# A change to a kernel

A Trainium2 kernel in Tile for eight cores. Each change is traced through the code before it is run; then its result is given, and at the end why.

## The inputs

From the reference program:

~~~python
D_MODEL = 1024
BATCH = 1
SEQ = 512
DEPTH = 1
HEAD_DIM = 64
A_Q_HEADS = 6
A_KV_HEADS = 2
A_GROUPS = A_Q_HEADS // A_KV_HEADS
B_Q_HEADS = 6
B_KV_HEADS = 2
B_GROUPS = B_Q_HEADS // B_KV_HEADS
M_HEADS = 4
N_MEM = 256
GRID_W = 64
Q_BLOCK = 128
WINDOW = 128
ROPE_THETA = 10000.0
N_BRANCHES = 3
N_EXPERTS = 32
TOP_K = 4
D_EXPERT = D_MODEL
SWIGLU_ALPHA = 1.702
SWIGLU_LIMIT = 7.0
MOE_BLOCK = 128
EPS = 1e-6
A_Q = A_Q_HEADS * HEAD_DIM
A_KV = A_KV_HEADS * HEAD_DIM
B_Q = B_Q_HEADS * HEAD_DIM
B_KV = B_KV_HEADS * HEAD_DIM
M_Q = M_HEADS * HEAD_DIM
GATE_W = N_BRANCHES * D_MODEL
IN_WIDTH = A_Q + 2 * A_KV + B_Q + 2 * B_KV + M_Q + GATE_W
kernel_name = "hybrid_gated_gqa_window_memory_moe_encoder"
_drawn_inputs = setup_float32
def setup_float32(seed: int = 0) -> dict:
    key = jax.random.key(0)
    ks = jax.random.split(key, 24)
    f32 = jnp.float32
    w = lambda k, shape, fan_in: jax.random.normal(k, shape, f32) * fan_in ** -0.5
    gain = lambda k, shape: 1.0 + 0.02 * jax.random.normal(k, shape, f32)
    small = lambda k, shape, sc: sc * jax.random.normal(k, shape, f32)
    L = DEPTH
    return {
        "x": jax.random.normal(ks[0], (BATCH, SEQ, D_MODEL), f32),
        "mem": jax.random.normal(ks[1], (BATCH, N_MEM, D_MODEL), f32),
        "norm_mix": gain(ks[2], (L, D_MODEL)),
        "w_in": w(ks[3], (L, D_MODEL, IN_WIDTH), D_MODEL),
        "q_norm_a": gain(ks[4], (L, HEAD_DIM)),
        "k_norm_a": gain(ks[5], (L, HEAD_DIM)),
        "sink_b": small(ks[6], (L, B_Q_HEADS), 0.5),
        "norm_mem": gain(ks[7], (L, D_MODEL)),
        "w_mem_kv": w(ks[8], (L, D_MODEL, 2 * M_Q), D_MODEL),
        "w_branch_a": w(ks[9], (L, A_Q, D_MODEL), A_Q),
        "w_branch_b": w(ks[10], (L, B_Q, D_MODEL), B_Q),
        "w_branch_m": w(ks[11], (L, M_Q, D_MODEL), M_Q),
        "w_out": w(ks[12], (L, D_MODEL, D_MODEL), D_MODEL),
        "norm_ffn": gain(ks[13], (L, D_MODEL)),
        "w_router": w(ks[14], (L, D_MODEL, N_EXPERTS), D_MODEL),
        "b_router": small(ks[15], (L, N_EXPERTS), 0.01),
        "w_gate_up": w(ks[16], (L, N_EXPERTS, D_MODEL, 2 * D_EXPERT), D_MODEL),
        "b_gate_up": small(ks[17], (L, N_EXPERTS, 2 * D_EXPERT), 0.02),
        "w_down": w(ks[18], (L, N_EXPERTS, D_EXPERT, D_MODEL), D_EXPERT),
        "b_down": small(ks[19], (L, N_EXPERTS, D_MODEL), 0.02),
        "norm_final": gain(ks[20], (D_MODEL,)),
    }
def setup_float32(seed=0):
    import zlib
    import numpy as np
    out = dict(_drawn_inputs(seed))
    spreads = {}
    factors = {'norm_mix': 3.018,
     'q_norm_a': 6.422,
     'k_norm_a': 7.023,
     'sink_b': 61.576,
     'norm_mem': 5.471,
     'b_gate_up': 18.361,
     'b_down': 21.312,
     'norm_final': 8.678,
     'norm_ffn': 4.428,
     'b_router': 6.634}
    for name, (base, spread) in spreads.items():
        noise = np.random.default_rng([zlib.crc32(name.encode()), seed]).standard_normal(out[name].shape)
        drawn = base * np.exp(spread * noise) if base else spread * noise
        out[name] = __import__('jax').numpy.asarray(drawn.astype(out[name].dtype))
    for name, factor in factors.items():
        out[name] = (out[name] * factor).astype(out[name].dtype)
    return out
def setup_inputs():
    return {k: jnp.asarray(v).astype(jnp.bfloat16) for k, v in setup_float32(0).items()}
~~~

## The kernel

This version passes the check below. Parts that the changes do not touch are left out, as marked.

~~~python
import numpy as np
import ml_dtypes
import concourse.bass as bass
from concourse import mybir
BF = mybir.dt.bfloat16
H16 = mybir.dt.float16
F32 = mybir.dt.float32
AF = mybir.ActivationFunctionType
OP = mybir.AluOpType
AX = mybir.AxisListType
GROUPS = [list(range(8))]
EPS = 1e-6
C = 104
# ... lines 14 to 22 left out
def _tables():
    s = np.arange(512)
    rows, cols = s // 64, s % 64
    def tab(pos, d):
        inv = np.float32(10000.0) ** (-np.arange(0, d, 2, dtype=np.float32) / np.float32(d))
        ang = pos.astype(np.float32)[:, None] * inv[None, :].astype(np.float32)
        c, sn = np.cos(ang), np.sin(ang)
        return np.concatenate([c, c], 1), np.concatenate([-sn, sn], 1)
    ca1, sa1 = tab(rows, 32)
    ca2, sa2 = tab(cols, 32)
    ca, sa = np.concatenate([ca1, ca2], 1), np.concatenate([sa1, sa2], 1)
    cb, sb = tab(s, 64)
    a = np.concatenate([ca, sa], 1).reshape(8, 64, 128)
    b = np.concatenate([cb, sb], 1).reshape(8, 64, 128)
    rope = np.concatenate([a, b], 1).astype(np.float32)
    win = np.where(np.abs(s[:, None] - s[None, :]) <= 128, 0.0, -240000.0)
    win = win.astype(ml_dtypes.bfloat16).reshape(8, 64, 512)
    p = np.arange(128)
    ident = np.eye(128, dtype=np.float32)
    sel = np.zeros((128, 3, 6), np.float32)
    hi = p // 64
    for q in range(128):
        sel[q, 0, 0 + hi[q]] = 1
        sel[q, 1, 3 + hi[q]] = 1
        sel[q, 2, 2 + 3 * hi[q]] = 1
    tri = np.zeros((128, 128), np.float32)
    tri[:64] = (p[:64, None] < (p[None, :] % 64))
    iota = np.tile(np.arange(128, dtype=np.float32), (128, 1))
# ... lines 51 to 61 stand in the diff
    x = ins["x"][0]
    w_in = ins["w_in"][0]
    pid_sp = nc.sync.partition_id()
    pid_dve = nc.vector.partition_id()
    def order(b, a, sync=False):
        cls = mybir.DependencyClass.Sync if sync else mybir.DependencyClass.NoSync
        raw = lambda v: v if isinstance(v, mybir.Instruction) else v.ins
        tc.add_manual_dep(raw(b), raw(a).name,
                          mybir.DependencyInfo(cls, mybir.DependencyReason.DATA), reason="order")
    def last_ins():
        return nc.cur_bb.bb.instructions[-1]
    bulk_log = []
    DEPTH = 4
    def bulk(out, in_, free=False):
        ins_ = nc.sync.dma_start(out=out, in_=in_)
        if not free and len(bulk_log) >= DEPTH:
            order(ins_, bulk_log[-DEPTH], sync=True)
        bulk_log.append(ins_)
        return ins_
    with tc.sbuf_pool(name="wp", bufs=10) as wp, tc.sbuf_pool(name="cst", bufs=1) as cp, \
            tc.psum_pool(name="ps", bufs=8) as pp:
        ta_cm = tc.sbuf_pool(name="ta", bufs=1)
        tp = ta_cm.__enter__()
        ap = tp
        def bank(shape, dt=F32):
            return pp.tile(shape, dt, name="bk", tag="bk")
        def wtile():
            return wp.tile([128, 4096], BF, name="w", tag="w")
        warm = cp.tile([128, 1], F32, name="warm")
# ... lines 91 to 104 stand in the diff
            for b in range(2):
                nc.sync.dma_start(out=wkv[:, k4 * 4:k4 * 4 + 4, b * 256:(b + 1) * 256],
                                  in_=w_in[k4 * 512:(k4 + 1) * 512, 384 + b * 640:640 + b * 640]
# ... lines 108 to 152 stand in the diff
        wo = [wtile() for _ in range(2)]
        for j in range(4):
            bulk(wo[j // 2][:, (j % 2) * 2048:(j % 2 + 1) * 2048].rearrange("p (k c) -> p k c", k=2),
                 ins["w_out"][0][j * 256:(j + 1) * 256, :].rearrange("(k p) c -> p k c", p=128))
        gffn = cp.tile([128, 512], BF, name="gffn")
        gfin = cp.tile([128, 512], BF, name="gfin")
        for t, v in ((gffn, ins["norm_ffn"][0]), (gfin, ins["norm_final"])):
            for h in range(2):
                nc.sync.dma_start(out=t[h * 64:(h + 1) * 64, :],
                                  in_=v[h * 512:(h + 1) * 512].unsqueeze(0).broadcast_to([64, 512]))
        br = cp.tile([128, 32], BF, name="br")
        nc.sync.dma_start(out=br[:], in_=ins["b_router"][0].unsqueeze(0).broadcast_to([128, 32]))
        bgr = cp.tile([64, 128], BF, name="bgr")
        nc.sync.dma_start(out=bgr[:], in_=ins["b_gate_up"][0].rearrange("e (c f) -> (e c) f", f=128))
        ys = cp.tile([128, 4, 1024], H16, name="ys", tag="big8", bufs=4)
        nc.gpsimd.dma_start(out=ys[C:C + 1].rearrange("p e c -> p (e c)"),
                            in_=ins["b_down"][0].rearrange("(o e) c -> o (e c)", o=1))
        def load_gu(e, q):
            t = wtile()
            src = ins["w_gate_up"][0, e].rearrange("(k p) c -> p k c", p=128)
            for hh in range(4):
                bulk(t[:, hh * 1024:(hh + 1) * 1024].rearrange("p (k c) -> p k c", k=2),
                     src[:, hh * 2:(hh + 1) * 2, q * 512:(q + 1) * 512])
            return t[:].rearrange("p (k c) -> p k c", k=8)
        def load_dn(e, q):
            t = wtile()
            src = ins["w_down"][0, e].rearrange("(k p) c -> p k c", p=128)
            for hh in range(4):
                bulk(t[:, hh * 1024:(hh + 1) * 1024].rearrange("p (k c) -> p k c", k=1),
                     src[:, q * 4 + hh:q * 4 + hh + 1, :])
            return t[:].rearrange("p (k c) -> p k c", k=4)
# ... lines 184 to 205 stand in the diff
            for _ in range(n):
                nc.tensor.matmul(bw[:], src[:, 0:128], src[:, 0:128].unsqueeze(1).broadcast_to([128, 4, 128]), start=True, stop=True)
        mhalf = cp.tile([128, 1], F32, name="mhalf")
        nc.vector.memset(mhalf[:], -0.5)
        expo = cp.tile([128, 1], F32, name="expo")
        nc.vector.memset(expo[0:64], -0.5)
        nc.vector.memset(expo[64:128], 0.0)
        m2 = cp.tile([128, 128], F32, name="m2")
        nc.vector.tensor_scalar(out=m2[:], in0=e2, scalar1=1.0 / 1024, scalar2=None, op0=OP.mult)
        identb = ap.tile([128, 128], BF, name="identb")
        nc.vector.tensor_copy(identb[:], ident)
        ones = cp.tile([128, 128], H16, name="ones")
# ... lines 218 to 230 stand in the diff
            nc.scalar.activation(junk[:], src, AF.Square, accum_out=ss[:])
            pm = bank([128, 1])
            nc.tensor.matmul(pm[:], m2[:], ss[:], start=True, stop=True)
            r = tp.tile([128, 1], F32, name="r_" + name)
            nc.vector.tensor_scalar(out=ss[:], in0=pm[:], scalar1=EPS, scalar2=None, op0=OP.add)
            nc.gpsimd.tensor_tensor(out=r[:], in0=ss[:], in1=mhalf[:], op=OP.pow)
            return r
        keep_warm(8, zz[:])
        r1 = rstd_half(x2[:], "x")
# ... lines 240 to 265 stand in the diff
            l = hT[:, k, :]
            for b in range(2):
                o = slice(b * 64, b * 64 + 64)
                nc.tensor.matmul(bkv[o, 0:256], l, wkv[:, k, b * 256:(b + 1) * 256], start=(k == 0), stop=(k == 7))
            for s in range(2):
                for b in range(2):
                    o = slice(b * 64, b * 64 + 64)
                    ov = swapped(bks[o, :], 2, 2 - b)
# ... lines 274 to 344 stand in the diff
            nc.scalar.activation(memT[:].rearrange("p (a k) t -> p a (k t)", a=2)[:, c], mem[:, c, :], AF.Square,
                                 scale=1.0 / 32, accum_out=ms[:, c:c + 1])
        pms = []
        for kh in range(2):
            pm = bank([128, 4, 256], BF)
            for k in range(4):
                for c in range(2):
# ... lines 352 to 374 stand in the diff
            pv3 = pscore[:].rearrange("p (r t) -> p r t", r=8)
            first = bi == 0
            sk = dict(start=first, stop=True, skip_group_check=not first)
            kall = lambda g: kv[g * 64:(g + 1) * 64, :, bi * 64:bi * 64 + 64]
# ... lines 379 to 391 stand in the diff
                    nc.tensor.matmul(pv3[r], qT[r, bi, 128:192], kall(g), **sk)
            sc[T, bi] = pscore
        def sm_a(key, ps_s, ncol, sink, fac=None):
            m = tp.tile([128, 1], F32, name="m", tag="m", bufs=6)
            nc.vector.tensor_reduce(out=m[:], in_=ps_s, axis=AX.X, op=OP.max)
            nb = tp.tile([128, 1], F32, name="nb", tag="nb", bufs=6)
            sm = tp.tile([128, 1], F32, name="sm", tag="sm", bufs=6)
            P = tp.tile([128, ncol], H16, name="P", tag="P%d" % ncol, bufs=3 if ncol == 512 else 2)
            es = None
            if fac is not None:
                nc.vector.tensor_scalar(out=nb[:], in0=m[:], scalar1=fac, scalar2=-1.0, op0=OP.mult, op1=OP.mult)
            elif sink is None:
                nc.vector.tensor_scalar(out=nb[:], in0=m[:], scalar1=-0.125, scalar2=None, op0=OP.mult)
            else:
                nc.vector.tensor_scalar(out=nb[:], in0=m[:], scalar1=0.125, scalar2=sink, op0=OP.mult, op1=OP.max)
                nc.vector.tensor_scalar(out=nb[:], in0=nb[:], scalar1=-1.0, scalar2=None, op0=OP.mult)
            nc.scalar.activation(P[:], ps_s, AF.Exp, bias=nb[:], scale=0.125 if fac is None else fac, accum_out=sm[:])
            if sink is not None:
                es = tp.tile([128, 1], F32, name="es", tag="es", bufs=3)
# ... lines 411 to 422 left out
        PT = [tp.tile([128, 8, 128], H16, name="PT%d" % T, tag="scr2", bufs=4) for T in range(3)]
        def pt_tile(T):
            pt = bank([128, 8, 128], H16)
            for R in range(8):
                for bi in range(2):
                    nc.tensor.transpose(pt[bi * 64:(bi + 1) * 64, R, :], sc["P", T, bi][:, R * 64:(R + 1) * 64], ident)
            return pt
        def pt_copy(T, pt):
            nc.vector.tensor_copy(PT[T][:, 0:4, :], pt[:, 0:4, :])
            nc.scalar.copy(PT[T][:, 4:8, :], pt[:, 4:8, :])
        gs = ap.tile([128, 8, 192], H16, name="gs")
        def gates(i):
            pz = bank([128, 8, 64])
            for k in range(8):
                nc.tensor.matmul(pz[:], wg[:, k, i * 128:(i + 1) * 128], hT_all[:, :, k * 64:(k + 1) * 64],
                                 start=(k == 0), stop=(k == 7))
            return pz
        def gates_act(i, pz):
            nc.scalar.activation(gs[:, :, i * 64:(i + 1) * 64], pz[:], AF.Tanh, scale=0.5)
        def A_(T, bi):
            sm_a(("P", T, bi), sc[T, bi][:], 512, snk3[:, T:T + 1] if bi == 1 else None, fs[:, T:T + 1] if bi == 0 else None)
# ... lines 444 to 508 stand in the diff
        def pv_one(T, osl, qsl, g):
            og = slice(g * 64, g * 64 + 64)
            for R in range(8):
                for bi in range(2):
                    kr = slice(bi * 64, bi * 64 + 64)
                    nc.tensor.matmul(po[bi][og, osl], kv[kr, R, 128 + g * 64:128 + (g + 1) * 64], PT[T][kr, R, qsl],
                                     start=(R == 0), stop=(R == 7))
        pv_one(0, slice(0, 128), slice(0, 128), 0)
        pv_one(1, slice(0, 128), slice(0, 128), 1)
        for g in range(2):
            pv_one(2, slice(128, 192), slice(g * 64, g * 64 + 64), g)
        ptm = bank([128, 4, 128], H16)
        for j in range(2):
            for c in range(2):
                nc.tensor.transpose(ptm[:, j * 2 + c, :], sc["P", "m", j][:, c * 128:(c + 1) * 128], ident)
        for bi in range(2):
            eng = (nc.vector.tensor_copy, nc.scalar.copy)[bi]
            eng(oT[:, 3 * bi:3 * bi + 3, :], po[bi][:].rearrange("p (i t) -> p i t", i=3))
# ... lines 527 to 530 left out
        pbr = [bank([128, 8, 64]) for _ in range(3)]
        def branch(b, ks):
            for R in range(8):
                for i, k in enumerate(ks):
                    nc.tensor.matmul(pbr[b][:, R, :], wbr[k][:, R * 128:(R + 1) * 128], oT[:, k, :],
                                     start=(i == 0), stop=(i == len(ks) - 1))
        def gate_mul(b, Rs):
            nc.vector.scalar_tensor_tensor(out=mm_[b][:, Rs], in0=g24[:, b * 8 + Rs.start:b * 8 + Rs.stop, :], scalar=1.0,
                                           in1=pbr[b][:, Rs], op0=OP.add, op1=OP.mult)
        branch(0, (0, 1, 2))
        gate_mul(0, slice(0, 8))
        pom = bank([128, 2, 64])
        for j in range(2):
# ... lines 544 to 550 stand in the diff
        gate_mul(1, slice(0, 8))
        branch(2, (6, 7))
        nc.vector.tensor_tensor(out=mm_[0][:], in0=mm_[0][:], in1=mm_[1][:], op=OP.add)
        keep_warm(6, zz[:])
        pxo = bank([128, 512])
        for hh in range(2):
            Rs = slice(hh * 4, hh * 4 + 4)
            gate_mul(2, Rs)
            nc.vector.tensor_tensor(out=mT[:, Rs], in0=mm_[0][:, Rs], in1=mm_[2][:, Rs], op=OP.add)
            for R in range(hh * 4, hh * 4 + 4):
                for h in range(2):
# ... lines 562 to 564 left out
        xn = cp.tile([128, 512], F32, name="xn")
        nc.vector.scalar_tensor_tensor(out=xn[:], in0=pxo[:], scalar=0.5, in1=x2[:], op0=OP.mult, op1=OP.add)
        wr32 = ap.tile([128, 8, 32], F32, name="wr32")
        nc.gpsimd.tensor_tensor(out=wr32[:], in0=wr[:], in1=gcol[:, 8:16].unsqueeze(2).broadcast_to([128, 8, 32]), op=OP.mult)
        bgT = cp.tile([128, 64], F32, name="bgT")
# ... lines 570 to 610 left out
        tm_cm = tc.sbuf_pool(name="tm", bufs=1, reuse_waits="tile")
        tp = tm_cm.__enter__()
# ... lines 613 to 618 left out
        for R in range(7):
# ... lines 620 to 641 left out
        def select(e):
            S = tp.tile([128, 8, C], H16, name="S", tag="S", bufs=2)
# ... lines 644 to 652 left out
        def gather(e):
            S = Ss[e]
# ... lines 655 to 731 left out
        def more_round(e):
            pb = [bank([128, 512]) for _ in range(4)]
            pbh = bank([128, 8, 128], H16)
            S = tp.tile([128, 8, C], H16, name="S", tag="S", bufs=2)
# ... lines 736 to 753 left out
            t2 = tp.tile([128, 512], F32, name="t2", tag="t2")
            for q in range(2):
                for j in range(2):
                    c0 = j * 1024 + q * 512
# ... lines 758 to 802 left out
        with tc.collective(replica_groups=GROUPS, shared_outs=[t[:] for t in yr + fa], sems=4) as cc:
            x3 = tp.tile([128, 512], F32, name="x3")
            ss3 = tp.tile([128, 2], F32, name="ss3")
            for a in range(2):
# ... lines 807 to 819 left out
                for R in range(0, 8, 2):
# ... lines 821 to 828 left out
                    else:
                        nc.tensor.matmul(pc[:].rearrange("p a b -> p (a b)"), ident,
                                         yp[:, a, R:R + 2, :].rearrange("p a b -> p (a b)"), start=False, stop=True,
                                         skip_group_check=True)
                        nc.scalar.copy(yp[:, a, R:R + 2, :], pc[:])
                cc.remote_dma_broadcast_einops(yr[a][:], yp[:, a], remote_sem=cc.sems[a], rearrange="R p S f -> S p R f")
                cc.wait_inc(cc.sems[a], 16, acquire=[yr[a][:]])
# ... lines 836 to 850 left out
            ov = outs[0][0].rearrange("(r t) (h c) -> h t r c", t=64, h=2)
            for a in range(2):
# ... lines 853 to 855 left out
                cc.remote_dma_broadcast_einops(fa[a][:], fo[:, asl], remote_sem=cc.sems[2 + a], repeat="R p f -> S p R f")
                cc.wait_inc(cc.sems[2 + a], 16, acquire=[fa[a][:]])
# ... lines 858 to 861 left out
~~~

## The check

Each version is built for the chip and then run in the instruction-level simulator with its race detector on. The run must end, and the outputs must be finite and agree with the reference within bounds. A version can fail by a data race, a semaphore race, a deadlock, NaN or inf, wrong values, a read of memory that it has not written, or a refusal by the build. The simulator fills memory that was never written with NaN and refuses most reads of bytes that still belong to an earlier tile. Tile gives a tile its slot at its first write; tiles of one tag take their slots in the order in which the code first writes them, while other ready work may be reordered; a deadlock over slots is found when the kernel is built.

## Change 1, to the kernel above

~~~diff
--- before.py
+++ after.py
@@ -51,11 +51,14 @@
     e2 = ((p[:, None] % 64) == (p[None, :] % 64)).astype(np.float32)
     h1 = np.concatenate([ident, e2], 1).astype(np.float16)
     h2 = np.concatenate([tri, iota, sel.reshape(128, 18)], 1).astype(np.float16)
-    return rope, win, h1, h2
+    ropet = rope.reshape(8, 2, 64, 2, 64).transpose(0, 4, 1, 3, 2).reshape(8, 64, 256)
+    ropet = np.concatenate([ropet, ropet], 1).astype(np.float16)
+    return rope, ropet, win, h1, h2
 def kernel(tc, ins, outs):
     nc = tc.nc
-    rope_np, win_np, h1_np, h2_np = _tables()
+    rope_np, ropet_np, win_np, h1_np, h2_np = _tables()
     rope_d = nc.inline_tensor(rope_np, name="ropetab")
+    ropet_d = nc.inline_tensor(ropet_np, name="ropettab")
     win_d = nc.inline_tensor(win_np, name="wintab")
     h1_d = nc.inline_tensor(h1_np, name="htab1")
     h2_d = nc.inline_tensor(h2_np, name="htab2")
@@ -91,14 +94,21 @@
         nc.vector.memset(warm[:], 0.0)
         x2 = cp.tile([128, 512], BF, name="x2")
         nc.sync.dma_start(out=x2[0:64, :], in_=x[:, 0:512])
-        nc.scalar.dma_start(out=x2[64:128, :], in_=x[:, 512:1024])
+        nc.sync.dma_start(out=x2[64:128, :], in_=x[:, 512:1024])
         h1 = cp.tile([128, 256], H16, name="h1")
         nc.sync.dma_start(out=h1[:], in_=h1_d[:, :])
         ident, e2 = h1[:, 0:128], h1[:, 128:256]
         gmix = ap.tile([128, 512], BF, name="gmix")
         for h in range(2):
-            nc.scalar.dma_start(out=gmix[h * 64:(h + 1) * 64, :],
-                                in_=ins["norm_mix"][0][h * 512:(h + 1) * 512].unsqueeze(0).broadcast_to([64, 512]))
+            nc.sync.dma_start(out=gmix[h * 64:(h + 1) * 64, :],
+                              in_=ins["norm_mix"][0][h * 512:(h + 1) * 512].unsqueeze(0).broadcast_to([64, 512]))
+        gk = ap.tile([128, 64], BF, name="gk")
+        nc.gpsimd.dma_start(out=gk[0:64, :], in_=ins["k_norm_a"][0].unsqueeze(0).broadcast_to([64, 64]))
+        grow = ap.tile([17, 128], BF, name="grow")
+        nc.gpsimd.dma_start(out=grow[0:8, :], in_=ins["norm_mem"][0].rearrange("(k p) -> k p", p=128))
+        nc.gpsimd.dma_start(out=grow[8:16, :], in_=ins["norm_ffn"][0].rearrange("(k p) -> k p", p=128))
+        nc.gpsimd.dma_start(out=grow[16:17, :].rearrange("p (a d) -> p a d", a=2),
+                            in_=ins["q_norm_a"][0].unsqueeze(0).unsqueeze(0).broadcast_to([1, 2, 64]))
         wkv_t = wtile()
         wkv = wkv_t[:].rearrange("p (k c) -> p k c", k=8)
         for k4 in range(2):
@@ -108,45 +118,44 @@
                                   .rearrange("(k p) c -> p k c", p=128))
         rp = ap.tile([128, 128], F32, name="rp")
         nc.sync.dma_start(out=rp[:], in_=rope_d[bass.ds(pid_sp, 1)].rearrange("a p f -> (a p) f"))
-        gq = ap.tile([128, 2, 64], BF, name="gq")
-        nc.gpsimd.dma_start(out=gq[0:64, 0, :], in_=ins["q_norm_a"][0].unsqueeze(0).broadcast_to([64, 64]))
-        nc.gpsimd.dma_start(out=gq[0:64, 1, :], in_=ins["k_norm_a"][0].unsqueeze(0).broadcast_to([64, 64]))
+        third, sixth = (pid_sp * 11) >> 5, (pid_sp * 11) >> 6
+        q0 = pid_sp * 64 + third * 448
+        wqs = ap.tile([128, 8, 128], BF, name="wqs")
+        for h, off in ((0, q0), (1, q0 + 192 - sixth * 64)):
+            nc.sync.dma_start(out=wqs[:, :, h * 64:(h + 1) * 64],
+                              in_=w_in[:, bass.ds(off, 64)].rearrange("(k p) c -> p k c", p=128))
+        rt = ap.tile([128, 4, 64], H16, name="rt")
+        nc.sync.dma_start(out=rt[:], in_=ropet_d[bass.ds(pid_sp, 1)].rearrange("a p f -> (a p) f"))
         h2c = cp.tile([128, 274], H16, name="h2c")
         nc.sync.dma_start(out=h2c[:], in_=h2_d[:, :])
         tri, iota, sel = h2c[:, 0:128], h2c[:, 128:256], h2c[:, 256:274]
-        wq_t = [wtile() for _ in range(2)]
-        wq = [t[:].rearrange("p (k c) -> p k c", k=4) for t in wq_t]
-        for (t, a, b) in ((0, 0, 4), (1, 0, 2), (1, 2, 4)):
-            for (c0, src, n) in ((0, 0, 384), (384, 640, 384), (768, 1280, 256)):
-                nc.sync.dma_start(out=wq[t][:, a:b, c0:c0 + n],
-                                  in_=w_in[(t * 4 + a) * 128:(t * 4 + b) * 128, src:src + n]
-                                  .rearrange("(k p) c -> p k c", p=128))
-        win = ap.tile([128, 512], BF, name="win")
-        for h in range(2):
-            nc.sync.dma_start(out=win[h * 64:(h + 1) * 64, :],
-                              in_=win_d[bass.ds(pid_sp, 1)].rearrange("a p f -> (a p) f"))
-        grow = ap.tile([16, 128], BF, name="grow")
-        nc.sync.dma_start(out=grow[0:8, :], in_=ins["norm_mem"][0].rearrange("(k p) -> k p", p=128))
-        nc.sync.dma_start(out=grow[8:16, :], in_=ins["norm_ffn"][0].rearrange("(k p) -> k p", p=128))
         snk = ap.tile([128, 6], BF, name="snk")
         nc.sync.dma_start(out=snk[:], in_=ins["sink_b"][0].unsqueeze(0).broadcast_to([128, 6]))
-        mem = ap.tile([128, 2, 1024], BF, name="mem", tag="m4", bufs=2)
-        nc.sync.dma_start(out=mem[:], in_=ins["mem"][0].rearrange("(c p) d -> p c d", p=128))
-        wms = ap.tile([128, 8, 64], BF, name="wms")
-        nc.sync.dma_start(out=wms[:], in_=ins["w_mem_kv"][0][:, bass.ds(pid_sp * 64, 64)].rearrange("(k p) c -> p k c", p=128))
+        win = ap.tile([64, 512], BF, name="win")
+        nc.sync.dma_start(out=win[:], in_=win_d[bass.ds(pid_sp, 1)].rearrange("a p f -> (a p) f"))
         wg_t = wtile()
         wg = wg_t[:, 0:3072].rearrange("p (k c) -> p k c", k=8)
-        for j in range(2):
+        def load_wg(j):
             bulk(wg[:, j * 4:j * 4 + 4, :], w_in[j * 512:(j + 1) * 512, bass.ds(pid_sp * 384 + 1536, 384)]
                  .rearrange("(k p) c -> p k c", p=128))
+        load_wg(0)
+        mem = ap.tile([128, 2, 1024], BF, name="mem", tag="m4", bufs=2)
+        memv = ins["mem"][0].rearrange("(c p) d -> p c d", p=128)
+        for c in range(2):
+            bulk(mem[:, c, :], memv[:, c, :])
+        wms = ap.tile([128, 8, 64], BF, name="wms")
+        bulk(wms[:], ins["w_mem_kv"][0][:, bass.ds(pid_sp * 64, 64)].rearrange("(k p) c -> p k c", p=128))
+        load_wg(1)
         wb = [wtile() for _ in range(2)]
         wb4 = [t[:].rearrange("p (i n) -> p i n", i=4) for t in wb]
-        bulk(wb4[0][:, 3, :], ins["w_branch_m"][0][0:128, :])
-        bulk(wb4[1][:, 3, :], ins["w_branch_m"][0][128:256, :])
         for bi, nm in enumerate(("w_branch_a", "w_branch_b")):
             for g in range(2):
                 bulk(wb4[bi][g * 64:(g + 1) * 64, 0:3, :],
                      ins[nm][0][g * 192:(g + 1) * 192, :].rearrange("(i d) n -> d i n", i=3))
+        for j in range(2):
+            for hp in range(2):
+                m0 = (j + 2 * hp) * 64
+                bulk(wb4[j][hp * 64:(hp + 1) * 64, 3, :], ins["w_branch_m"][0][m0:m0 + 64, :])
         wbr = [wb4[0][:, i, :] for i in range(3)] + [wb4[1][:, i, :] for i in range(3)] + [wb4[0][:, 3, :], wb4[1][:, 3, :]]
         wr = ap.tile([128, 8, 32], BF, name="wr")
         nc.sync.dma_start(out=wr[:], in_=ins["w_router"][0].rearrange("(k p) c -> p k c", p=128))
@@ -184,22 +193,22 @@
         hT_all = cp.tile([128, 8, 512], H16, name="hT_all", tag="big8", bufs=4)
         h2a = cp.tile([128, 8, 512], H16, name="h2a", tag="big8", bufs=4)
         kv = ap.tile([128, 8, 256], H16, name="kv")
+        qr = ap.tile([128, 8, 64], H16, name="qr")
         gT = ap.tile([128, 8, 192], H16, name="gT")
         Ga = cp.tile([128, 8, 32], H16, name="Ga")
         kmv = ap.tile([128, 8, 128], H16, name="kmv")
-        cc_cm = tc.collective(replica_groups=GROUPS, shared_outs=[kv[:], hT_all[:], gT[:], h2a[:], Ga[:], kmv[:]], sems=6)
+        cc_cm = tc.collective(replica_groups=GROUPS, sems=7,
+                              shared_outs=[kv[:], hT_all[:], gT[:], h2a[:], Ga[:], kmv[:], qr[:]])
         cc = cc_cm.__enter__()
-        sent = []
         def exchange(i, dst, src, **how):
             cc.remote_dma_broadcast_einops(dst, src, remote_sem=cc.sems[i], **how)
-            sent.append(last_ins())
             cc.wait_inc(cc.sems[i], 16, acquire=[dst])
         ET = mybir.EngineType
         ms_cm = tc.manual_schedule(engines={ET.PE, ET.Activation, ET.DVE, ET.Pool})
         ms_cm.__enter__()
         zz = cp.tile([128, 128], BF, name="zz")
         nc.vector.memset(zz[:], 0.0)
-        nc.vector.memset(gq[64:128], 1.0)
+        nc.vector.memset(gk[64:128], 1.0)
         nc.scalar.activation(warm[:], warm[:], AF.Exp)
         def keep_warm(n, src):
             bw = bank([128, 4, 128])
@@ -218,13 +227,15 @@
         nc.gpsimd.memset(ones[:], 1.0)
         ident32 = cp.tile([128, 128], F32, name="ident32")
         nc.gpsimd.tensor_copy(ident32[:], ident)
-        gsw = ap.tile([128, 2, 64], BF, name="gsw")
+        ones32 = cp.tile([128, 1], F32, name="ones32")
+        nc.vector.memset(ones32[:], 1.0)
+        gsw = ap.tile([128, 64], BF, name="gsw")
         nc.gpsimd.memset(gsw[64:128], 1.0)
-        gv, gw = (t[0:64].rearrange("p s (a b c) -> p (s a) b c", a=2, b=2) for t in (gq, gsw))
+        gv, gw = (t[0:64].rearrange("p (a b c) -> p a b c", a=2, b=2) for t in (gk, gsw))
         for b in range(2):
             nc.gpsimd.tensor_copy(gw[:, :, b, :], gv[:, :, 1 - b, :])
-        ct = ap.tile([128, 2, 64], F32, name="ct")
-        st = ap.tile([128, 2, 64], F32, name="st")
+        ct = ap.tile([128, 64], F32, name="ct")
+        st = ap.tile([128, 64], F32, name="st")
         def rstd_half(src, name, warm_n=0):
             junk = tp.tile([128, 512], BF, name="junk", tag="junk")
             ss = tp.tile([128, 1], F32, name="ss_" + name)
@@ -240,26 +251,16 @@
         keep_warm(5, zz[:])
         h16 = tp.tile([128, 512], H16, name="h16")
         nc.vector.scalar_tensor_tensor(out=h16[:], in0=x2[:], scalar=r1[:], in1=gmix[:], op0=OP.mult, op1=OP.mult)
-        nc.gpsimd.tensor_tensor(out=ct[:], in0=rp[:, 0:64].unsqueeze(1).broadcast_to([128, 2, 64]), in1=gq[:], op=OP.mult)
-        nc.gpsimd.tensor_tensor(out=st[:], in0=rp[:, 64:128].unsqueeze(1).broadcast_to([128, 2, 64]), in1=gsw[:], op=OP.mult)
+        nc.gpsimd.tensor_tensor(out=ct[:], in0=rp[:, 0:64], in1=gk[:], op=OP.mult)
+        nc.gpsimd.tensor_tensor(out=st[:], in0=rp[:, 64:128], in1=gsw[:], op=OP.mult)
         ph = bank([128, 4, 128], H16)
         for c in range(4):
             nc.tensor.transpose(ph[:, c, :], h16[:, c * 128:(c + 1) * 128], ident)
         hT = ap.tile([128, 8, 64], H16, name="hT")
         nc.vector.tensor_copy(hT[:].rearrange("p (h c) t -> p c h t", h=2), ph[:].rearrange("p c (h t) -> p c h t", h=2))
+        exchange(1, hT_all[:], hT[:].rearrange("p k t -> p (k t)"), repeat="R p f -> S p R f")
         def swapped(ap2, heads, a):
             return ap2.rearrange("p (h b c) -> p h b c", h=heads * a, b=2)
-        def rope_parts(pz, pzs, nh, gi, name):
-            def scratch(nm):
-                if nh == 6:
-                    return tp.tile([128, 512], F32, name=nm + name, tag="scr2", bufs=4)[:, 0:384].rearrange("p (h d) -> p h d", h=6)
-                return tp.tile([128, nh, 64], F32, name=nm + name)[:]
-            sq, t1, t2 = scratch("sq"), scratch("t1"), scratch("t2")
-            bc = lambda t: t[:, gi, :].unsqueeze(1).broadcast_to([128, nh, 64])
-            hd = lambda p: p.rearrange("p (h d) -> p h d", d=64)
-            nc.scalar.activation(sq.rearrange("p h d -> p (h d)"), pz, AF.Square, scale=0.125)
-            nc.vector.tensor_tensor(out=t2, in0=hd(pzs), in1=bc(st), op=OP.mult)
-            return sq, t1, t2, lambda: nc.vector.tensor_tensor(out=t1, in0=hd(pz), in1=bc(ct), op=OP.mult)
         bkv = bank([128, 512])
         bks = bank([128, 128])
         for k in range(8):
@@ -274,71 +275,65 @@
                     wv = swapped(wkv[:, k, b * 256:b * 256 + 128], 2, 2 - b)
                     nc.tensor.matmul(ov[:, :, s, :], l, wv[:, :, 1 - s, :], start=(k == 0 and s == 0),
                                      stop=(k == 7 and s == 1), skip_group_check=True)
+        g16 = tp.tile([17, 128], H16, name="g16")
+        nc.gpsimd.tensor_copy(g16[:], grow[:])
+        pgt_ = bank([128, 18], H16)
+        nc.tensor.transpose(pgt_[:, 0:17], g16[:], ident[0:17, 0:17])
         pay = ap.tile([128, 256], H16, name="pay")
         k16 = tp.tile([128, 2, 64], H16, name="k16")
-        sqk, t1k, t2k, mul1k = rope_parts(bkv[:, 0:128], bks[:], 2, 1, "k")
+        kf = [tp.tile([128, 2, 64], F32, name="kf%d" % i) for i in range(3)]
+        hd = lambda p: p.rearrange("p (h d) -> p h d", d=64)
+        bc2 = lambda t: t[:].unsqueeze(1).broadcast_to([128, 2, 64])
+        nc.scalar.activation(kf[0][:], hd(bkv[:, 0:128]), AF.Square, scale=0.125)
+        nc.vector.tensor_tensor(out=kf[2][:], in0=hd(bks[:]), in1=bc2(st), op=OP.mult)
         nc.scalar.copy(pay[:, 128:256], bkv[:, 128:256])
         ssk = tp.tile([128, 2], F32, name="ssk")
-        nc.vector.tensor_reduce(out=ssk[:], in_=sqk, axis=AX.X, op=OP.add)
+        nc.vector.tensor_reduce(out=ssk[:], in_=kf[0][:], axis=AX.X, op=OP.add)
         nc.vector.tensor_scalar(out=ssk[:], in0=ssk[:], scalar1=EPS, scalar2=None, op0=OP.add)
         fack = tp.tile([128, 2], F32, name="fack")
         nc.gpsimd.tensor_tensor(out=fack[:], in0=ssk[:], in1=expo[:].broadcast_to([128, 2]), op=OP.pow)
-        mul1k()
-        nc.vector.tensor_tensor(out=t1k, in0=t1k, in1=t2k, op=OP.add)
-        nc.vector.tensor_tensor(out=k16[:], in0=t1k, in1=fack[:].unsqueeze(2).broadcast_to([128, 2, 64]), op=OP.mult)
-        bq = bank([128, 512])
-        bqs = bank([128, 384])
-        def q_proj(k):
-            l = hT[:, k, :]
-            w = wq[k // 4][:, k % 4, :]
-            for s in range(2):
-                for b in range(2):
-                    o = slice(b * 64, b * 64 + 64)
-                    ov = swapped(bqs[o, :], 6, 2 - b)
-                    wv = swapped(w[:, b * 384:(b + 1) * 384], 6, 2 - b)
-                    nc.tensor.matmul(ov[:, :, s, :], l, wv[:, :, 1 - s, :], start=(k == 0 and s == 0),
-                                     stop=(k == 7 and s == 1), skip_group_check=True)
-            for b in range(2):
-                o = slice(b * 64, b * 64 + 64)
-                nc.tensor.matmul(bq[o, 0:384], l, w[:, b * 384:(b + 1) * 384], start=(k == 0), stop=False,
-                                 skip_group_check=True)
-            for b in range(2):
-                o = slice(b * 64, b * 64 + 64)
-                nc.tensor.matmul(bq[o, 384:512], l, w[:, 768 + b * 128:768 + (b + 1) * 128], start=False, stop=(k == 7),
-                                 skip_group_check=True)
-        for k in range(4):
-            q_proj(k)
-        g16 = tp.tile([16, 128], H16, name="g16")
-        pgt_ = bank([128, 16], H16)
-        gcol = tp.tile([128, 16], F32, name="gcol")
+        nc.vector.tensor_tensor(out=kf[1][:], in0=hd(bkv[:, 0:128]), in1=bc2(ct), op=OP.mult)
+        nc.vector.tensor_tensor(out=kf[1][:], in0=kf[1][:], in1=kf[2][:], op=OP.add)
+        gcol = tp.tile([128, 17], F32, name="gcol")
+        nc.vector.tensor_copy(gcol[:], pgt_[:, 0:17])
+        gqh = tp.tile([128, 1], H16, name="gqh")
+        nc.vector.tensor_copy(gqh[:], pgt_[:, 16:17])
+        nc.vector.tensor_tensor(out=k16[:], in0=kf[1][:], in1=fack[:].unsqueeze(2).broadcast_to([128, 2, 64]), op=OP.mult)
         pkt = bank([128, 128], H16)
         nc.tensor.transpose(pkt[:], k16[:].rearrange("p a d -> p (a d)"), ident)
         nc.vector.tensor_copy(pay[:, 0:128], pkt[:])
         exchange(0, kv[:], pay[:], repeat="R p f -> S p R f")
-        exchange(1, hT_all[:], hT[:].rearrange("p k t -> p (k t)"), repeat="R p f -> S p R f")
-        for k in range(4, 8):
-            q_proj(k)
-        q16 = tp.tile([128, 6, 64], H16, name="q16")
-        sqq, t1q, t2q, mul1q = rope_parts(bq[:, 0:384], bqs[:], 6, 0, "q")
-        mul1q()
-        gi6 = lambda t: t.rearrange("p (g i) d -> p g i d", g=2)
-        nc.vector.tensor_tensor(out=q16[:].rearrange("p (i g) d -> p g i d", g=2), in0=gi6(t1q), in1=gi6(t2q), op=OP.add)
-        qm16 = tp.tile([128, 128], H16, name="qm16")
-        nc.scalar.copy(qm16[:], bq[:, 384:512])
-        ssq = tp.tile([64, 6], F32, name="ssq")
-        nc.vector.tensor_reduce(out=ssq[:], in_=sqq[0:64], axis=AX.X, op=OP.add)
-        nc.vector.tensor_scalar(out=ssq[:], in0=ssq[:], scalar1=EPS, scalar2=None, op0=OP.add)
-        fq = tp.tile([64, 6], F32, name="fq")
-        nc.gpsimd.tensor_tensor(out=fq[:], in0=ssq[:], in1=mhalf[0:64].broadcast_to([64, 6]), op=OP.pow)
-        keep_warm(10, zz[:])
-        pq = bank([128, 4, 128], H16)
-        for i in range(3):
-            nc.tensor.transpose(pq[:, i, :], q16[:, 2 * i:2 * i + 2, :].rearrange("p a d -> p (a d)"), ident)
-        nc.tensor.transpose(pq[:, 3, :], qm16[:], ident)
-        qT = tp.tile([128, 2, 192], H16, name="qT")
-        nc.vector.tensor_copy(qT[:].rearrange("p b (i t) -> p i b t", i=3), pq[:, 0:3].rearrange("p i (b t) -> p i b t", b=2))
-        qmT = tp.tile([128, 128], H16, name="qmT")
-        nc.scalar.copy(qmT[:], pq[:, 3])
+        perm = [ap.tile([128, 128], H16, name="perm%d" % b) for b in range(2)]
+        for b in range(2):
+            pv = perm[b][:].rearrange("p (a b c) -> p a b c", b=2, c=16 << b)
+            iv = ident.rearrange("p (a b c) -> p a b c", b=2, c=16 << b)
+            for s in range(2):
+                nc.gpsimd.tensor_copy(pv[:, :, s, :], iv[:, :, 1 - s, :])
+        pgs = bank([128, 1])
+        nc.tensor.matmul(pgs[:], perm[0][:], gqh[:], start=True, stop=True)
+        gqs = tp.tile([128, 1], F32, name="gqs")
+        nc.vector.tensor_copy(gqs[:], pgs[:])
+        ctT = ap.tile([128, 2, 64], F32, name="ctT")
+        stT = ap.tile([128, 2, 64], F32, name="stT")
+        nc.gpsimd.tensor_scalar(out=ctT[:, 0], in0=rt[:, 0], scalar1=gcol[:, 16:17], scalar2=None, op0=OP.mult)
+        nc.gpsimd.tensor_scalar(out=stT[:, 0], in0=rt[:, 1], scalar1=gqs[:], scalar2=None, op0=OP.mult)
+        nc.gpsimd.tensor_copy(ctT[:, 1], rt[:, 2])
+        nc.gpsimd.tensor_copy(stT[:, 1], rt[:, 3])
+        keep_warm(8, zz[:])
+        bq = bank([128, 8, 64])
+        for k in range(8):
+            nc.tensor.matmul(bq[:], wqs[:, k, :], hT_all[:, :, k * 64:(k + 1) * 64], start=(k == 0), stop=(k == 7))
+        qs = ap.tile([128, 8, 64], H16, name="qs")
+        nc.vector.tensor_copy(qs[:, 0:4], bq[:, 0:4])
+        nc.scalar.copy(qs[:, 4:8], bq[:, 4:8])
+        exchange(6, qr[:], qs[:], rearrange="R p S f -> S p R f")
+        wmg = tp.tile([128, 8, 64], H16, name="wmg")
+        nc.gpsimd.tensor_tensor(out=wmg[:], in0=wms[:], in1=gcol[:, 0:8].unsqueeze(2).broadcast_to([128, 8, 64]), op=OP.mult)
+        snk3 = cp.tile([128, 3], F32, name="snk3")
+        tsel = tp.tile([128, 3, 6], F32, name="tsel")
+        nc.vector.tensor_tensor(out=tsel[:], in0=sel.rearrange("p (a b) -> p a b", a=3),
+                                in1=snk[:].unsqueeze(1).broadcast_to([128, 3, 6]), op=OP.mult)
+        nc.vector.tensor_reduce(out=snk3[:], in_=tsel[:], axis=AX.X, op=OP.add)
         memT = tp.tile([128, 8, 256], BF, name="memT", tag="m4", bufs=2)
         ms = tp.tile([128, 2], F32, name="ms")
         for c in range(2):
@@ -352,23 +347,32 @@
                     nc.tensor.transpose(pm[:, k, c * 128:(c + 1) * 128],
                                         mem[:, c, (kh * 4 + k) * 128:(kh * 4 + k + 1) * 128], identb[:])
             pms.append(pm)
-        pf = bank([128, 6])
-        nc.tensor.matmul(pf[:], m2[0:64, :], fq[:], start=True, stop=True)
-        fs6 = tp.tile([128, 3, 6], F32, name="fs6")
-        nc.vector.scalar_tensor_tensor(out=fs6[:], in0=pf[:].unsqueeze(1).broadcast_to([128, 3, 6]), scalar=128.0,
-                                       in1=sel.rearrange("p (a b) -> p a b", a=3), op0=OP.mult, op1=OP.mult)
+        mr = tp.tile([128, 2], F32, name="mr")
+        nc.vector.tensor_scalar(out=ms[:], in0=ms[:], scalar1=EPS, scalar2=None, op0=OP.add)
+        nc.gpsimd.tensor_tensor(out=mr[:], in0=ms[:], in1=mhalf[:].broadcast_to([128, 2]), op=OP.pow)
+        nc.vector.tensor_copy(memT[:, 0:4, :], pms[0][:])
+        nc.scalar.copy(memT[:, 4:8, :], pms[1][:])
+        qf = [tp.tile([128, 512], F32, name="qf%d" % i, tag="scr2", bufs=4)[:, 0:384]
+              .rearrange("p (b i t) -> p b i t", b=2, i=3) for i in range(2)]
+        sq = tp.tile([128, 192], F32, name="sq")
+        qT = tp.tile([128, 2, 192], H16, name="qT")
+        psw = bank([128, 2, 192])
+        for b in range(2):
+            nc.tensor.matmul(psw[:, b, :], perm[b][:], qr[:, 3 * b:3 * b + 3, :], start=True, stop=True)
+        b3 = lambda t: t[:].unsqueeze(2).broadcast_to([128, 2, 3, 64])
+        nc.vector.tensor_tensor(out=qf[0], in0=qr[:, 0:6, :].rearrange("p (b i) t -> p b i t", b=2), in1=b3(ctT), op=OP.mult)
+        nc.scalar.activation(sq[:], qr[:, 0:3, :].rearrange("p i t -> p (i t)"), AF.Square)
+        nc.vector.tensor_tensor(out=qf[1], in0=psw[:].rearrange("p b (i t) -> p b i t", i=3), in1=b3(stT), op=OP.mult)
+        nc.vector.tensor_tensor(out=qT[:].rearrange("p b (i t) -> p b i t", i=3), in0=qf[0], in1=qf[1], op=OP.add)
+        pf = bank([128, 3])
+        for T in range(2):
+            r = slice(T * 64, T * 64 + 64)
+            nc.tensor.matmul(pf[:, T:T + 1], sq[r, 0:128], ones32[r, :], start=True, stop=True)
+            nc.tensor.matmul(pf[r, 2:3], sq[r, 128:192], ones32[r, :], start=True, stop=True)
+        fse = tp.tile([128, 3], F32, name="fse")
+        nc.vector.tensor_scalar(out=fse[:], in0=pf[:], scalar1=64 * EPS, scalar2=None, op0=OP.add)
         fs = tp.tile([128, 3], F32, name="fs")
-        nc.vector.tensor_reduce(out=fs[:], in_=fs6[:], axis=AX.X, op=OP.add)
-        nc.gpsimd.tensor_copy(g16[:], grow[:])
-        nc.tensor.transpose(pgt_[:], g16[:], ident[0:16, 0:16])
-        nc.vector.tensor_copy(gcol[:], pgt_[:])
-        wmg = tp.tile([128, 8, 64], H16, name="wmg")
-        snk3 = cp.tile([128, 3], F32, name="snk3")
-        tsel = tp.tile([128, 3, 6], F32, name="tsel")
-        nc.vector.tensor_tensor(out=tsel[:], in0=sel.rearrange("p (a b) -> p a b", a=3),
-                                in1=snk[:].unsqueeze(1).broadcast_to([128, 3, 6]), op=OP.mult)
-        nc.vector.tensor_reduce(out=snk3[:], in_=tsel[:], axis=AX.X, op=OP.add)
-        nc.gpsimd.tensor_tensor(out=wmg[:], in0=wms[:], in1=gcol[:, 0:8].unsqueeze(2).broadcast_to([128, 8, 64]), op=OP.mult)
+        nc.gpsimd.tensor_tensor(out=fs[:], in0=fse[:], in1=mhalf[:].broadcast_to([128, 3]), op=OP.pow)
         sc = {}
         def scores(T, bi):
             pscore = bank([128, 512])
@@ -379,13 +383,13 @@
             if T < 2:
                 r = slice(T * 64, T * 64 + 64)
                 if bi == 1:
-                    nc.tensor.matmul(pscore[:], e2[r, :], win[r, :], start=True, stop=False, skip_group_check=True)
+                    nc.tensor.matmul(pscore[:], e2[0:64, :], win[:], start=True, stop=False, skip_group_check=True)
                 nc.tensor.matmul(pv3, qT[r, bi, 0:128], kall(T), **sk)
             else:
                 for g in range(2):
                     r = slice(g * 64, g * 64 + 64)
                     if bi == 1:
-                        nc.tensor.matmul(pscore[r, :], e2[r, 0:64], win[r, :], start=True, stop=False,
+                        nc.tensor.matmul(pscore[r, :], e2[0:64, 0:64], win[:], start=True, stop=False,
                                          skip_group_check=True)
                 for g in range(2):
                     r = slice(g * 64, g * 64 + 64)
@@ -444,65 +448,59 @@
         def B_(T, bi):
             sm_b(("P", T, bi), 512)
         for T in range(2):
-            for bi in range(2):
+            for bi in (1, 0):
                 scores(T, bi)
-        A_(0, 0)
-        mr = tp.tile([128, 2], F32, name="mr")
-        nc.vector.tensor_scalar(out=ms[:], in0=ms[:], scalar1=EPS, scalar2=None, op0=OP.add)
-        nc.gpsimd.tensor_tensor(out=mr[:], in0=ms[:], in1=mhalf[:].broadcast_to([128, 2]), op=OP.pow)
-        A_(0, 1)
-        nc.vector.tensor_copy(memT[:, 0:4, :], pms[0][:])
-        nc.scalar.copy(memT[:, 4:8, :], pms[1][:])
-        B_(0, 0)
-        A_(1, 0)
         pmk = bank([128, 2, 64])
         for c in range(2):
             for k in range(8):
                 nc.tensor.matmul(pmk[:, c, :], memT[:, k, c * 128:(c + 1) * 128], wmg[:, k, :], start=(k == 0), stop=(k == 7))
-        for T in (2,):
-            for bi in range(2):
-                scores(T, bi)
-        B_(0, 1)
-        pt0 = pt_tile(0)
         pay2 = ap.tile([128, 2, 64], H16, name="pay2")
+        A_(0, 1)
         for c in range(2):
             nc.vector.tensor_scalar(out=pay2[:, c, :], in0=pmk[:, c, :], scalar1=mr[:, c:c + 1], scalar2=None, op0=OP.mult)
         exchange(5, kmv[:], pay2[:].rearrange("p c f -> p (c f)"), repeat="R p f -> S p R f")
+        A_(0, 0)
+        z0 = gates(0)
+        B_(0, 1)
         A_(1, 1)
+        B_(0, 0)
+        gates_act(0, z0)
+        for bi in (1, 0):
+            scores(2, bi)
+        pt0 = pt_tile(0)
+        A_(1, 0)
+        z1 = gates(1)
+        B_(1, 1)
         pt_copy(0, pt0)
+        A_(2, 1)
         B_(1, 0)
-        z0 = gates(0)
+        pt1 = pt_tile(1)
+        gates_act(1, z1)
         A_(2, 0)
-        gates_act(0, z0)
-        B_(1, 1)
-        pt1 = pt_tile(1)
-        A_(2, 1)
+        z2 = gates(2)
+        B_(2, 1)
         pt_copy(1, pt1)
+        B_(2, 0)
+        gates_act(2, z2)
+        exchange(2, gT[:], gs[:], rearrange="R p S f -> S p R f")
+        g24 = gT[:].rearrange("p r (i t) -> p (r i) t", i=3)
         pkm = bank([128, 2, 256], H16)
-        for h in range(4):
-            for c in range(2):
-                hp = h % 2
-                nc.tensor.transpose(pkm[hp * 64:(hp + 1) * 64, h // 2, c * 128:(c + 1) * 128],
-                                    kmv[:, h, c * 64:(c + 1) * 64], ident)
+        for j in range(2):
+            for hp in range(2):
+                for c in range(2):
+                    nc.tensor.transpose(pkm[hp * 64:(hp + 1) * 64, j, c * 128:(c + 1) * 128],
+                                        kmv[:, j + 2 * hp, c * 64:(c + 1) * 64], ident)
         kmT = tp.tile([128, 2, 256], H16, name="kmT")
         nc.scalar.copy(kmT[:], pkm[:])
-        B_(2, 0)
-        z1 = gates(1)
+        pt2 = pt_tile(2)
         psm = bank([128, 2, 256])
         for j in range(2):
             for hp in range(2):
                 r = slice(hp * 64, hp * 64 + 64)
-                nc.tensor.matmul(psm[r, j, :], qmT[r, j * 64:(j + 1) * 64], kmT[r, j, :], start=True, stop=True)
-        gates_act(1, z1)
-        B_(2, 1)
-        pt2 = pt_tile(2)
+                nc.tensor.matmul(psm[r, j, :], qr[r, 6 + j, :], kmT[r, j, :], start=True, stop=True)
+        pt_copy(2, pt2)
         for j in range(2):
             sm_a(("P", "m", j), psm[:, j, :], 256, None)
-        pt_copy(2, pt2)
-        z2 = gates(2)
-        gates_act(2, z2)
-        exchange(2, gT[:], gs[:], rearrange="R p S f -> S p R f")
-        g24 = gT[:].rearrange("p r (i t) -> p (r i) t", i=3)
         for j in range(2):
             sm_b(("P", "m", j), 256)
         po = [bank([128, 192]) for _ in range(2)]
@@ -544,7 +542,7 @@
             for c in range(2):
                 for hp in range(2):
                     r = slice(hp * 64, hp * 64 + 64)
-                    nc.tensor.matmul(pom[r, j, :], kmv[:, 4 + 2 * j + hp, c * 64:(c + 1) * 64],
+                    nc.tensor.matmul(pom[r, j, :], kmv[:, 4 + j + 2 * hp, c * 64:(c + 1) * 64],
                                      PTm[:, j * 2 + c, hp * 64:(hp + 1) * 64], start=(c == 0), stop=(c == 1))
         nc.scalar.copy(oT[:, 6:8, :], pom[:])
         branch(1, (3, 4, 5))
~~~

### Trace

1. The hunks, in order.
   - `_tables`: adds `ropet`, shape (8,128,256).
   - Loads: the scalar-queue DMAs of `x2` and `gmix` move to sync. `gq` becomes `gk`, and `grow` gets 17 rows.
   - `wqs` and `rt` replace the `wq` tiles; `win` shrinks from 128 to 64 rows; `mem`, `wms`, `wg` and `w_branch_m` loads are reordered.
   - Collective: new shared out `qr`, `sems=7`, `sent` removed.
   - k path: `kf` scratch; exchange 1 moves ahead of exchange 0.
   - q path: projection for all tokens in `bq`, exchange 6, `perm`, `ctT`/`stT`, `psw`, `pf`, `fs`.
   - `scores`: `e2[0:64]` with `win[:]`.
   - Softmax order changes; memory heads are re-paired as `j + 2 * hp`.

2. Column offsets. `third = (pid*11)>>5` gives 0,0,0,1,1,1,2,2 and `sixth` gives 0,0,0,0,0,0,1,1. `q0` is 0, 64, 128, 640, 704, 768, 1280, 1344. The second half starts at 192, 256, 320, 832, 896, 960, 1408, 1472. The A queries occupy 0 to 383, B 640 to 1023, memory 1280 to 1535, so ranks 0 to 5 hold head pairs (i, i+3), and ranks 6 and 7 hold memory heads (0,2) and (1,3). The offsets are right.

3. Memory pairing. `qr[r, 6 + j, :]` is head j+2hp; `kmv[:, j + 2 * hp, ...]`, `kmv[:, 4 + j + 2 * hp, ...]` and `m0 = (j + 2 * hp) * 64` all follow it. For j=1, hp=1 each names head 3. Consistent.

4. Rope table. `reshape(8,2,64,2,64).transpose(0,4,1,3,2)` gives [rank, d, branch, cos/sin, t], so `rt` rows 0 to 3 are A cos, A sin, B cos, B sin, duplicated over both partition halves. `perm[0]` swaps blocks of 16, `perm[1]` blocks of 32; both are symmetric. `gqs` is the permuted gain for the sine term. The values agree with the rope.

5. Normalisation. `pf` sums 64 squares, and `(pf + 64*EPS)^-0.5` equals 0.125 times the reciprocal rms. `sm_a` uses `fac` without another 0.125. Column T covers queries (i=0,1; t) of group T, and column 2 covers i=2 for both groups, as `sel` orders them. Closed numerically.

6. Is `pgt_` with 17 columns at risk from the paired 2-byte transpose writes? The Trainium skill's PSUM page says that an odd count zeroes the half-word after the last. `bank([128, 18], H16)` has column 17 spare, and no printed line reads it. Closed.

7. Producers of new names. `gk[0:64]` comes by DMA and `gk[64:128]` by memset. `grow` rows 0 to 7, 8 to 15 and 16 have three DMAs. `qr` is filled by exchange 6, whose `wait_inc(..., 16, acquire=[dst])` precedes the reads. `hT_all` is acquired under exchange 1 before `bq`. `ones32` is memset. Nothing is read unwritten.

8. Slots. In `P512` with `bufs=3` the writes are P01, P00, P11, then P10 (needs P01, read by `B_(0, 1)` earlier), P21 (needs P00, read by `B_(0, 0)` earlier), P20 (needs P11, read by `B_(1, 1)`, which precedes `A_(2, 0)`). `scr2` takes two `qf`, three `PT` and later `xnT`: the fifth needs `qf[0]` and the sixth `qf[1]`, both already consumed by `qT`. Banks from scores: 01, 00, 11, 10, pmk, z0, 21, 20; the ninth, `pt0`, needs one of them free, and `A_(0, 1)`, which consumes 01, is earlier. Before `pt1`, 11 was consumed, before `z2`, 10, and before `psm`, 21. No cycle.

9. Operand legality. `sq` and `ones32` are both F32. `psw` takes 1536 of 2048 bytes. The Pool operations read only SBUF. `rt[:]` is [128,4,64] against a [128,256] source, and `psw[:, b, :]` is [128,192] against [128,3,64]: element counts agree, and the Trainium skill does not say that ranks must.

10. Row tiles in `scores`. Formerly `e2[r, :], win[r, :]` and `qT[r, bi, 0:128]` shared partitions r, so for T=1 both matmuls used array rows 64 to 127. Now, for T=1, bi=1, `nc.tensor.matmul(pscore[:], e2[0:64, :], win[:], ...)` uses rows 0 to 63, and the next instruction, `matmul(pv3, qT[r, bi, 0:128], kall(T), **sk)`, uses rows 64 to 127. Both write all four quadrants of one bank, 512 columns each. Does queue order separate them? The skill's PSUM page reports that two TensorE writes from different row tiles of one tiling mode into one bank and quadrant raise the collision error, and that software must synchronise them. Nothing between the two lines does; same-engine order supplies no wait.

11. Same question for T=2, bi=1. `pscore[64:128]` is written from rows 0 to 63 by `e2[0:64, 0:64]`, later from rows 64 to 127 by `qT[64:128]`. The g=0 matmul stands between, but it is itself a rows 0 to 63 instruction and waits on nothing. The overlap remains open. T=0 stays on one row tile.

12. `pf`. Trip T=0 writes `pf[:, 0:1]` and `pf[0:64, 2:3]` from rows 0 to 63; trip T=1 writes `pf[:, 1:2]` and `pf[64:128, 2:3]` from rows 64 to 127 into the same bank and quadrants. `pf[0:64, 2:3]` and `pf[:, 1:2]` are adjacent, and `pf[:, 0:1]` and `pf[:, 1:2]`, of one tiling mode, are unsynchronised and on different row tiles: a second instance, met earlier than the scores.

13. Could unchanged patterns show this is tolerated? `psm[r, j]` pairs row tile r with output partitions r, and `pv_one` sends each `kr` to its own `po[bi]`: both keep row tiles in separate quadrants or banks. They are no counterexample.

14. Weighing. Arithmetic, slots and producers close. The unclosed places are `pf` and the T=1 and T=2 window bias, where unsynchronised row tiles write one PSUM bank and quadrant. The forecast is a PSUM bank conflict, met first at `pf`. The remaining doubt is whether the simulator's detector orders TensorE writes by queue alone.

Verdict before the run: it fails with a data race (chance of passing: 42 in 100).

### Result

The version failed with a data race.

~~~text
concourse.bass_interp.WorkerRaceCondition: Worker process crashed during simulation: 1 (exit code 1), 2 (exit code 1), 3 (exit code 1), 4 (exit code 1), 5 (exit code 1), 7 (exit code 1), 8 (exit code 1)
Worker 1 raised bass_rust.PsumBankConflict: PSUM bank conflict (core 0): PE WRITE(bk_417) and the earlier PE WRITE(bk_417) both use PSUM bank 3, partitions 0-31, and nothing orders them: the earlier instruction is PE instruction #206 and engine PE is only synchronized with PE instructions through #201. PSUM collision: two Tensor Engine matmuls from different row tiles (stationary operands at SBUF partitions 0 and 64, tiling mode 64x128) write the same PSUM bank quadrant (partitions 0-127 and 0-127) without ordering. The PE array runs different row tiles of one tiling mode concurrently; on trn2 [cut]
Prior Instruction I-418 :  PE Matmult wait:S[Activation_88]>=9 out=[dt.float32@bk_417_set:[[3, 128], [1, 1]]] in=[dt.float32@ones32_211_set:[[1, 64], [1, 1]], dt.float32@sq_408_set:[[192, 64], [1, 128]]] start_tensor_calc=True stop_tensor_calc=True tile_size=(64, 128) tile_position=(0, 0)  layer=timed_kernel
Current Instruction I-420 :  PE Matmult out=[dt.float32@bk_417_set+1:[[3, 128], [1, 1]]] in=[dt.float32@ones32_211_set+64:[[1, 64], [1, 1]], dt.float32@sq_408_set+12288:[[192, 64], [1, 128]]] start_tensor_calc=True stop_tensor_calc=True tile_size=(64, 128) tile_position=(64, 0)  layer=timed_kernel
Prior Instruction Traceback:
File "kernel.py", line 370, in kernel
nc.tensor.matmul(pf[:, T:T + 1], sq[r, 0:128], ones32[r, :], start=True, stop=True)
Current Instruction Traceback:
File "kernel.py", line 370, in kernel
nc.tensor.m
~~~

## Trying a fix

Step 12 found this fault: I-418 writes `pf[:, 0:1]` from row tile (0, 0), I-420 writes `pf[:, 1:2]` from (64, 0), in one bank, with PE ordered only through #201. Steps 10 and 11 name the same slip in `scores`, where the 64-row `win` forces row tile 0.

~~~diff
--- before.py
+++ after.py
@@ -132,6 +132,8 @@
         snk = ap.tile([128, 6], BF, name="snk")
         nc.sync.dma_start(out=snk[:], in_=ins["sink_b"][0].unsqueeze(0).broadcast_to([128, 6]))
-        win = ap.tile([64, 512], BF, name="win")
-        nc.sync.dma_start(out=win[:], in_=win_d[bass.ds(pid_sp, 1)].rearrange("a p f -> (a p) f"))
+        win = ap.tile([128, 512], BF, name="win")
+        for h in range(2):
+            nc.sync.dma_start(out=win[h * 64:(h + 1) * 64, :],
+                              in_=win_d[bass.ds(pid_sp, 1)].rearrange("a p f -> (a p) f"))
         wg_t = wtile()
         wg = wg_t[:, 0:3072].rearrange("p (k c) -> p k c", k=8)
@@ -228,6 +230,8 @@
         ident32 = cp.tile([128, 128], F32, name="ident32")
         nc.gpsimd.tensor_copy(ident32[:], ident)
-        ones32 = cp.tile([128, 1], F32, name="ones32")
-        nc.vector.memset(ones32[:], 1.0)
+        ones32 = cp.tile([128, 2], F32, name="ones32")
+        nc.vector.memset(ones32[:], 0.0)
+        for T in range(2):
+            nc.vector.memset(ones32[T * 64:T * 64 + 64, T:T + 1], 1.0)
         gsw = ap.tile([128, 64], BF, name="gsw")
         nc.gpsimd.memset(gsw[64:128], 1.0)
@@ -368,6 +372,6 @@
         for T in range(2):
             r = slice(T * 64, T * 64 + 64)
-            nc.tensor.matmul(pf[:, T:T + 1], sq[r, 0:128], ones32[r, :], start=True, stop=True)
-            nc.tensor.matmul(pf[r, 2:3], sq[r, 128:192], ones32[r, :], start=True, stop=True)
+            nc.tensor.matmul(pf[:, T:T + 1], sq[:, 0:128], ones32[:, T:T + 1], start=True, stop=True)
+            nc.tensor.matmul(pf[r, 2:3], sq[:, 128:192], ones32[:, T:T + 1], start=True, stop=True)
         fse = tp.tile([128, 3], F32, name="fse")
         nc.vector.tensor_scalar(out=fse[:], in0=pf[:], scalar1=64 * EPS, scalar2=None, op0=OP.add)
@@ -384,5 +388,5 @@
                 r = slice(T * 64, T * 64 + 64)
                 if bi == 1:
-                    nc.tensor.matmul(pscore[:], e2[0:64, :], win[:], start=True, stop=False, skip_group_check=True)
+                    nc.tensor.matmul(pscore[:], e2[r, :], win[r, :], start=True, stop=False, skip_group_check=True)
                 nc.tensor.matmul(pv3, qT[r, bi, 0:128], kall(T), **sk)
             else:
@@ -390,5 +394,5 @@
                     r = slice(g * 64, g * 64 + 64)
                     if bi == 1:
-                        nc.tensor.matmul(pscore[r, :], e2[0:64, 0:64], win[:], start=True, stop=False,
+                        nc.tensor.matmul(pscore[r, :], e2[r, 0:64], win[r, :], start=True, stop=False,
                                          skip_group_check=True)
                 for g in range(2):
~~~

All four `pf` matmuls now contract 128 partitions; the zeros in `ones32` drop the other group's squares, so the sums stay. In `scores`, bias and product share row tile `r` in each quadrant. `win` keeps 1024 bytes per partition and `ones32` grows by 4; no PSUM tile is added. The doubt is a second fault behind the first, perhaps in the new exchange 6 or the reordered softmax. Chance of passing: 80 in 100.

The patched version passed the check.

The pass confirms that full-height contractions for `pf` and matching row tiles in `scores` satisfy the detector; the patched version was not run on a chip. It cures the fault: no different row tiles share a quadrant in either place, and no wait is added. It gives up the 64-row `win`, so the table is loaded twice again, and half of each `pf` contraction now multiplies zeros. The `scores` hunks were not tested alone.

## Why change 1 failed

The Trainium skill's PSUM page gives the rule: different row tiles of one tiling mode may not write one bank and quadrant unordered, and TensorE queue order is not enough. Before the change, `pf` was a single matmul on `m2[0:64, :]`, and in `scores` the bias read `e2[r, :], win[r, :]` on the same partitions as `qT[r, bi, 0:128]`.

On a chip the results would be at risk: the skill page measured error 1004 at four or more columns and silently wrong sums at one or two. `pf` writes one column per matmul.

The trace in hindsight. Step 12 decided it: same bank, same quadrants, row tiles 0 and 64, met before the scores. It calls `pf[0:64, 2:3]` and `pf[:, 1:2]` adjacent; they are, but the reported prior is the write before that, `pf[:, 0:1]`. Steps 10 and 11 found the same pattern in `scores`. No run reported it: the first stopped at `pf`, and the patch mended both places at once.

Step 13 holds: `psm` keeps row tiles in separate quadrants, `pv_one` in separate banks. The first result settles step 14's doubt: the detector does not take PE queue order as ordering between row tiles of one tiling mode that write one bank and quadrant. Step 8's "No cycle" is borne out, since a deadlock over slots would have been found at the build. The arithmetic of steps 2 to 5 is borne out by the patched version, which agrees with the reference and changes none of it except where zeros join the sums in `pf`.

To carry over. When a matmul's operands move to other partitions, or partial results from both partition halves go into one PSUM tile, compare the start partitions of the stationary operands: different row tiles of one tiling mode writing the same bank and quadrant need a wait or an explicit drain, separate PSUM tiles, operands placed on one row tile as the patch does in `scores`, or one contraction over all partitions with zeros in the half that must not count.
